# Two-layer conditioned transformer: HGRN, differential and windowed attention, mixture of experts

A Trainium2 kernel in Tile, and a series of changes to it. Each change is traced through the code, then its result is given.

The kernel runs an even layer (four HGRN heads and four differential-attention heads) and an odd layer (windowed attention with sinks), each followed by a routed mixture of experts. `ada_group` computes the modulation of a layer in three groups of 2048 columns and stores them in the DRAM tiles `MOD[0]` and `MOD[1]`; it is a generator, advanced between steps of the mixers. Most weights arrive through `load_raw` into the four-slot `rawp` pool (in `ffn` also into `raw2`), and `split` turns most of them into a high and a low float32r part, which `mm3` multiplies with three matmuls. The constants of `a["const"]` sit in one tile, `ct`, filled by two DMAs: columns 0 to 127 at the start and the rest in `even_mixer`. Tile orders all engines and DMAs from the accesses to each tile, and a tile whose tag has no free slot waits until an earlier tile of that tag is released.

## The inputs

The reference program's inputs, by name, type and shape:

~~~text
x: float32 [1, 512, 1024]
c: float32 [1, 1024]
ctx: float32 [1, 256, 1024]
c_ctx: float32 [1024]
ada_w: float32 [2, 1024, 6144]
ada_b: float32 [2, 6144]
norm_mix_g: float32 [2, 1024]
norm_ffn_g: float32 [2, 1024]
even_w_in: float32 [1, 1024, 4096]
even_w_out: float32 [1, 1024, 1024]
hgrn_lb_logits: float32 [3, 2, 512]
hgrn_onorm_g: float32 [1, 128]
diff_lambda: float32 [1, 4, 64]
diff_subln_g: float32 [1, 128]
odd_w_qkv: float32 [1, 1024, 1536]
odd_w_out: float32 [1, 1024, 1024]
swa_sink: float32 [1, 16]
router_w: float32 [1024, 16]
router_b: float32 [16]
moe_w_gate: float32 [2, 16, 1024, 1024]
moe_w_up: float32 [2, 16, 1024, 1024]
moe_w_down: float32 [2, 16, 1024, 1024]
final_norm_g: float32 [1024]
~~~

## The kernel

This version passes the check below. Parts that the changes do not touch are left out, as marked.

~~~python
from contextlib import ExitStack
import numpy as np
import concourse.bass as bass
import concourse.tile as tile
from concourse import mybir
from concourse.bass import ds
FT = mybir.dt.float32
FR = mybir.dt.float32r
BF = mybir.dt.bfloat16
I32 = mybir.dt.int32
U8 = mybir.dt.uint8
AF = mybir.ActivationFunctionType
OP = mybir.AluOpType
AX = mybir.AxisListType
PSUM = bass.MemoryType.PSUM
DRAM = bass.MemoryType.DRAM
D = 1024
SEQ = 512
CTX = 256
NT = 6
NL = 4
EPS = 1e-6
NE = 16
OVMAX = 12
NRAW = [5, 6]
# ... lines 26 to 37 left out
SLOTS = [slot_plan(2), slot_plan(0)]
def const_arrays():
    c = {}
    p = np.arange(128)
    def rows(v):
        return np.tile(np.asarray(v, np.float64).reshape(1, -1), (128, 1))
# ... lines 44 to 87 left out
def body(tc, a):
    nc = tc.nc
    V, S, G, T = nc.vector, nc.scalar, nc.gpsimd, nc.tensor
    off = const_arrays()[2]
    def row_bc(ap, n, offset=0):
        return bass.AP(tensor=ap.tensor, offset=ap.offset + offset, ap=[[0, 128], [1, n]])
    with ExitStack() as top:
        cp = top.enter_context(tc.tile_pool(name="const", bufs=1))
        dp = top.enter_context(tc.tile_pool(name="dram", bufs=1, space=DRAM))
        rawp = top.enter_context(tc.tile_pool(name="raw", bufs=4))
        wp = top.enter_context(tc.tile_pool(name="wp", bufs=5))
        ct = cp.tile([128, a["const"].shape[1]], FT, name="ct")
        S.dma_start(ct[:, :128], a["const"][:, :128])
        def C(k):
            return ct[:, off[k][0]:off[k][0] + off[k][1]]
        ident = C("ident")
        onesb = cp.tile([128, 128], BF, name="onesb")
        V.memset(onesb, 1.0)
        mhalf = cp.tile([128, 8], FT, name="mhalf")
        V.memset(mhalf, -0.5)
        nbs = [sum(x[1]) for x in SLOTS]
        YD = dp.tile([(max(nbs) + OVMAX) * 128, D], FT, name="YD")
        YC = dp.tile([NT * 128, D], FT, name="YC")
        FD = dp.tile([128, 5 * 768], FT, name="FD")
        MOD = [dp.tile([2, 6 * D], FT, name=f"MOD{i}") for i in range(2)]
        def rstd_of(pool, ss, n, width):
            v = pool.tile([128, n], FT, name="rv")
            V.tensor_scalar(v, ss, 1.0 / width, EPS, OP.mult, OP.add)
            r = pool.tile([128, n], FT, name="rr")
            G.tensor_tensor(r, v, mhalf[:, :n], OP.pow)
            return r
        def load_raw(ap, pool=None):
            shape = list(ap.shape)
            n = int(np.prod(shape[1:]))
            raw = (pool or rawp).tile([128, 2048], FT, name="raw")
            v = raw[:, :n]
            if len(shape) == 3:
                v = v.rearrange("p (a b) -> p a b", a=shape[1])
                nc.sync.dma_start(v, ap)
            else:
                v = v.rearrange("p (a b c) -> p a b c", a=shape[1], b=shape[2])
                for i in range(shape[2]):
                    nc.sync.dma_start(v[:, :, i], ap[:, :, i])
            return v
        def split(raw):
            k, n = raw.shape[1], int(np.prod(raw.shape[2:]))
            step = min(k, 1024 // n)
            out = []
            for k0 in range(0, k, step):
                src = raw[:, k0:k0 + step]
                parts = []
                for x in ("wh", "wl"):
                    t = wp.tile([128, 1024], FR, name=x)[:, :step * n]
                    parts.append(t)
                if len(raw.shape) == 4:
                    v = [x.rearrange("p (k a b) -> p k a b", k=step, a=raw.shape[2]) for x in parts]
                else:
                    v = [x.rearrange("p (k a) -> p k a", k=step) for x in parts]
                S.activation(v[0], src, AF.Copy)
                V.tensor_sub(v[1], src, v[0].bitcast(FT))
                f = [x.rearrange("p (k a) -> p k a", k=step) for x in parts]
                out += [(f[0][:, i], f[1][:, i]) for i in range(step)]
            return out
# ... lines 151 to 156 left out
        def mm3(o, xh, xl, wh, wl, start, stop):
            T.matmul(o, xh, wh, start=start, stop=False)
            T.matmul(o, xh, wl, start=False, stop=False)
            T.matmul(o, xl, wh, start=False, stop=stop)
        def conditioning():
            with tc.tile_pool(name="cnd", bufs=1) as p, tc.tile_pool(name="cndp", bufs=1, space=PSUM) as pp:
                cr = p.tile([16, 128], FT, name="cr")
                S.dma_start(cr[0:8, :], a["c"].rearrange("o (k p) -> (o k) p", p=128))
                S.dma_start(cr[8:16, :], a["c_ctx"].rearrange("(k p) -> k p", p=128))
                ps = pp.tile([128, 16], FT, name="ps")
                T.transpose(ps, cr, ident[:16, :16])
                cT = cp.tile([128, 8, 32], FT, name="cT")
# ... lines 169 to 171 left out
        def ada_group(pool, acc, li, grp, burst=2):
            w = a["ada_w"][li, :, 2048 * grp:2048 * grp + 2048].rearrange("(k p) n -> p k n", p=128)
            p0 = 0 if grp else 64
            gr = pool.tile([128, 512], FT, name="gr", bufs=1)
            br = gr[64 - p0:68 - p0]
            V.memset(gr[p0:p0 + 64], 0.0)
            G.dma_start(br, a["ada_b"][li, 2048 * grp:2048 * grp + 2048].rearrange("(i n) -> i n", i=4))
            if grp != 1:
                g = a["norm_ffn_g" if grp else "norm_mix_g"]
                for i in range(2):
                    G.dma_start(gr[p0 + 32 * i:p0 + 32 * i + 2], bass.AP(tensor=g.tensor, offset=g.offset + li * D + 512 * i,
                                                                         ap=[[0, 2], [1, 512]]))
            raws = [load_raw(w[:, k:k + 1]) for k in range(min(burst, 4))]
            row = pool.tile([128, 512], FT, name="mrow", bufs=1)
            for k in range(8):
                if k % burst == 0:
                    ps = acc()
                raw = raws.pop(0)
                for i in range(4):
                    T.matmul(ps[32 * i:32 * i + 32], cT[:, k], raw[:, 0, 512 * i:512 * i + 512], start=k % burst == 0,
                             stop=k > 1 and k % burst == burst - 1, tile_position=(0, 32 * i))
                if k == 1:
                    for i in range(4):
                        T.matmul(ps[32 * i:32 * i + 32], ident[64 - p0:68 - p0, 64 - p0 + i:65 - p0 + i].to_broadcast([4, 32]), br,
                                 start=False, stop=burst == 2, tile_position=(64 - p0, 32 * i))
                ahead = k + min(burst, 4)
                if ahead < 8:
                    raws.append(load_raw(w[:, ahead:ahead + 1]))
                if k % burst == burst - 1:
                    if k > burst:
                        V.tensor_add(row, row, ps)
                    elif grp == 1 or burst < 8:
                        S.activation(row, ps, AF.Copy)
                    if k < 7:
                        yield
            src = row if burst < 8 else ps
            if grp != 1:
                if src is ps:
                    S.activation(row[64 - p0:128 - p0], src[64 - p0:128 - p0], AF.Copy)
                V.scalar_tensor_tensor(row[p0:p0 + 64], src[p0:p0 + 64], 1.0, gr[p0:p0 + 64], OP.add, OP.mult)
            for i in range(4):
                G.dma_start(MOD[li][:, 2048 * grp + 512 * i:2048 * grp + 512 * i + 512], row[32 * i:32 * i + 2])
            yield
            return row
        def mod_bc(pool, li, part, v, name, bufs=None):
            t = pool.tile([128, D], FT, name=name, bufs=bufs)
            S.dma_start(t, row_bc(MOD[li], D, v * 6 * D + part * D))
            return t
        def normed(wk, x, out=None):
            ss = wk.tile([128, 1], FT, name="ss")
            xn = wk.tile([128, D], FT, name="xn", bufs=2 if out is None else 1)
# ... lines 223 to 227 left out
        def hT_tile(hh, hl, wk, pp, t, x, modT):
# ... lines 229 to 231 left out
            for q in range(2):
                pt = pp.tile([128, 512], FT, name="acc").rearrange("p (a b) -> p a b", a=4)
                h = wk.tile([128, 4, 128], FT, name="hx")
# ... lines 235 to 245 left out
        def ada_first(pool, acc, li, burst=2):
            row = yield from ada_group(pool, acc, li, 0, burst)
            pt = acc()
            for b in range(4):
                T.transpose(pt[:, 128 * b:128 * b + 128], row[:, 128 * b:128 * b + 128], ident)
            modT = cp.tile([128, 16, 2], FT, name=f"modT{li}")
            V.tensor_copy(modT.rearrange("p (i b) v -> p i b v", i=4),
                          pt.rearrange("p (b i r) -> p i b r", b=4, i=4)[:, :, :, :2])
            return modT
        def rope(pool, dst, src, t, n):
            def hv(x):
                return x.rearrange("p (n a b c) -> p n a b c", n=n, a=2, b=2)
            cos = C("cos")[:, 64 * t:64 * t + 64]
            sin = C("sin")[:, 64 * t:64 * t + 64].rearrange("p (a b c) -> p a b c", a=2, b=2)
            t1 = pool.tile([128, 64 * n], FT, name="rp1", bufs=1)
            t2 = pool.tile([128, 64 * n], FT, name="rp2", bufs=1)
# ... lines 262 to 267 left out
        def stacked(pool, q, n):
            qv = q.rearrange("p (n d) -> p n d", n=n)
            qs = pool.tile([128, n, 2, 64], FR, name="qs2")
# ... lines 271 to 273 left out
        def doubled(pool, k, n, bufs=None):
            kv = k if len(k.shape) == 3 else k.rearrange("p (n d) -> p n d", n=n)
            kv = kv[:, :, None, :].to_broadcast([128, n, 2, 64])
            kh, kl = (pool.tile([128, n, 2, 64], FR, name=x, bufs=bufs) for x in ("kh2", "kl2"))
# ... lines 278 to 280 left out
        def y_parts(pool, pt, gain):
            yh = pool.tile([128, 4, 128], FR, name="yh")
            yl = pool.tile([128, 4, 128], FR, name="yl")
# ... lines 284 to 286 left out
        def even_mixer(modT1, streams):
            w_in = a["even_w_in"][0].rearrange("(k p) n -> p k n", p=128)
            with ExitStack() as es:
                hp = es.enter_context(tc.tile_pool(name="eh", bufs=1))
                wc = es.enter_context(tc.tile_pool(name="ec", bufs=2))
                h0 = tc.alloc_tile_pool(name="h0", bufs=1, side="right")
                hh = h0.tile([128, 8, 768], FR, name="hh")
                hl = h0.tile([128, 8, 768], FR, name="hl")
                pq = ExitStack()
                pp = pq.enter_context(tc.tile_pool(name="fp", bufs=5, space=PSUM))
                pb = pq.enter_context(tc.tile_pool(name="fpb", bufs=1, space=PSUM))
                def acc():
                    return pp.tile([128, 512], FT, name="acc")
                def big():
                    return pb.tile([128, 1024], FT, name="big")
                su = ExitStack()
                wu = su.enter_context(tc.tile_pool(name="esu", bufs=1))
                xk = su.enter_context(tc.tile_pool(name="x0", bufs=2))
                lr = wu.tile([24, 128], FT, name="lr", bufs=1)
                S.dma_start(lr, a["hgrn_lb_logits"].rearrange("l d (h p) -> (l d h) p", p=128))
                dl = wu.tile([128, 4, 64], FT, name="dl", bufs=1)
                S.dma_start(dl.rearrange("p a b -> p (a b)"), row_bc(a["diff_lambda"], 256))
                gains = cp.tile([128, 2], FT, name="gains")
                gr_ = wu.tile([2, 128], FT, name="gr_", bufs=1)
# ... lines 311 to 313 left out
                for t in range(NT):
                    x = xk.tile([128, D], FT, name="x", bufs=NT)
# ... lines 316 to 318 left out
                xT = xk.tile([128, 8, 768], FT, name="xT", bufs=1)
# ... lines 320 to 334 left out
                lx = hp.tile([128, 8], FT, name="lx")
                V.tensor_reduce(lx, lv, AX.X, OP.max)
                le = hp.tile([128, 8, 3], FT, name="le")
                V.tensor_tensor(le, lv, lx[:, :, None].to_broadcast([128, 8, 3]), OP.subtract)
                S.activation(le, le, AF.Exp)
                ls = hp.tile([128, 8], FT, name="ls")
                V.tensor_reduce(ls, le, AX.X, OP.add)
                V.reciprocal(ls, ls)
                lb = hp.tile([128, 8], FT, name="lb")
                V.tensor_mul(lb, le[:, :, 0], ls)
                oml = hp.tile([128, 8], FT, name="oml")
# ... lines 346 to 349 left out
                dm = wu.tile([128, 2, 64], FT, name="dm", bufs=1)
                V.tensor_mul(dm, dl[:, 0::2], dl[:, 1::2])
                de = hp.tile([128, 2], FT, name="de")
                V.tensor_reduce(de, dm, AX.X, OP.add)
                S.activation(de, de, AF.Exp)
                nlam = hp.tile([128, 1], FT, name="nlam")
                V.tensor_sub(nlam, de[:, 1:2], de[:, 0:1])
                V.tensor_scalar(nlam, nlam, 1.0, 0.2, OP.mult, OP.subtract)
                modT = finish(ada)
                def b_weights(h):
                    ws = []
                    for kh in range(2):
                        ap = w_in[:, 4 * kh:4 * kh + 4, 2560:4096].rearrange("p k (s c) -> p k s c", s=3)
                        ws += split(load_raw(ap[:, :, :, 128 * h:128 * h + 128]))
                    return ws
                def b_product(ps, k, t, wh, wl):
                    sl = slice(128 * t, 128 * t + 128)
                    mm3(ps[:, :384], hh[:, k, sl], hl[:, k, sl], wh, wl, k == 0, k == 7)
                wsb = {0: b_weights(0)}
                nc.sync.dma_start(ct[:, 128:], a["const"][:, 128:])
                first = [acc() for _ in range(4)]
                for k in range(8):
                    h = xk.tile([128, 768], FT, name="hx")
                    for v, sl in ((0, slice(0, 512)), (1, slice(512, 768))):
                        if (k + v) % 2:
                            S.activation(h[:, sl], xT[:, k, sl], AF.Identity, scale=modT[:, 8 + k, v:v + 1], bias=modT[:, k, v:v + 1])
                        else:
                            V.tensor_scalar(h[:, sl], xT[:, k, sl], modT[:, 8 + k, v:v + 1], modT[:, k, v:v + 1], OP.mult, OP.add)
# ... lines 378 to 383 left out
                def store_y(y, col):
                    G.dma_start(YC[:, col:col + 128].rearrange("(t p) c -> p t c", p=128), y)
                def a_proj(h, out, wk, spill=False):
                    if not spill:
                        out.extend(wk.tile([128, 768], FT, name=n) for n in ("f0", "f1", "f2"))
                    for m in range(3):
                        ws = split(load_raw(w_in[:, :, 512 * m + 128 * h:512 * m + 128 * h + 128]))
                        for s in range(2):
                            sl = slice(384 * s, 384 * s + 384)
                            ps = acc()[:, :384]
                            for k, (wh, wl) in enumerate(ws):
                                mm3(ps, wh, wl, hh[:, k, sl], hl[:, k, sl], k == 0, k == 7)
                            yield
                            f = wk.tile([128, 384], FT, name="sp") if spill else out[m][:, sl]
                            S.activation(f, ps, AF.Sigmoid)
                            if m == 0:
                                V.scalar_tensor_tensor(f, ps, 128.0 ** -0.5, f, OP.mult, OP.mult)
                            else:
                                i = 4 * (m - 1) + h
                                S.activation(f, f, AF.Identity, scale=oml[:, i:i + 1], bias=lb[:, i:i + 1])
# ... lines 404 to 409 left out
                    if not spill:
                        out.extend(wk.tile([128, NT, 128], FT, name=n) for n in ("iv", "gv"))
                    for t in range(NT):
# ... lines 413 to 417 left out
                        if spill:
                            x = wk.tile([128, 384], FT, name="sp")
# ... lines 420 to 427 left out
                def a_fetch(out, wk):
                    out.extend(wk.tile([128, 768], FT, name=n) for n in ("f0", "f1", "f2"))
                    out.extend(wk.tile([128, NT, 128], FT, name=n) for n in ("iv", "gv"))
                    for i, x in enumerate(out):
                        if i < 3:
                            S.dma_start(x, FD[:, 768 * i:768 * i + 768])
                        else:
                            S.dma_start(x, FD[:, 2304:].rearrange("p (t s c) -> p s t c", s=2, c=128)[:, i - 3])
                def level_ap(ar, plane, h, c=None):
                    base = ar[:, plane, 64 * (c or 0):64 * (c or 0) + 1]
                    dims = [[2 * h, (384 if c is None else 32) // h], [768 + h, 2], [1, h]]
                    return bass.AP(tensor=ar.tensor, offset=base.offset, ap=[list(ar.ap[0])] + dims)
                def hgrn(h, q, ff, fb, v, g, y, fill, wk):
                    ar = wk.tile([128, 4, 768], FT, name="ar", bufs=1)
                    KF, KB, QB, QF = (ar[:, i] for i in range(4))
                    S.activation(KF, ff, AF.Identity, scale=-1.0, bias=1.0)
                    S.activation(KB, fb, AF.Identity, scale=-1.0, bias=1.0)
                    V.tensor_mul(QF, q, ff)
                    V.tensor_mul(QB, q, fb)
                    ks = wk.tile([128, 768], FT, name="ks", tag="km", bufs=1)
                    V.tensor_add(ks, KF, KB)
                    sc = wk.tile([128, NT, 128], FT, name="sc", bufs=1)
                    sd = wk.tile([128, NT, 64], FT, name="sd", bufs=1)
                    def halves(key, query):
                        ps = big()
                        for c in range(NT):
                            for i in range(2):
                                T.matmul(ps[64 * i:64 * i + 64, 64 * c:64 * c + 64], key(2 * c + i), query(2 * c + i),
                                         start=True, stop=True, tile_position=(0, 64 * i))
                        return ps[:, :384].rearrange("p (c t) -> p c t", c=NT)
                    def cols(x):
                        return lambda b: x[:, 64 * b:64 * b + 64]
# ... lines 460 to 463 left out
                    for lv_ in range(7):
                        h_ = 1 << lv_
                        km = wk.tile([128, 768], FT, name="km", tag="km", bufs=1)
# ... lines 467 to 483 left out
                        ntf = wk.tile([128, nb], FT, name=f"tf{lv_ % 2}", bufs=1)
                        ntb = wk.tile([128, nb], FT, name=f"tb{lv_ % 2}", bufs=1)
# ... lines 486 to 490 left out
                    for K, tot, order in ((KF, tf, (4, 5, 0, 1, 2, 3)), (KB, tb, (5, 4, 3, 2, 1, 0))):
# ... lines 492 to 495 left out
                        kt = wk.tile([128, NT, 128], FT, name="kt", tag="km", bufs=1)
# ... lines 497 to 505 left out
                        for c, nx in zip(order[:5], order[1:]):
                            s_ = wk.tile([128, 128], FT, name="st", bufs=11)
# ... lines 508 to 526 left out
                    sq = wc.tile([128, 128], FT, name="osq", bufs=1)
                    ss = wc.tile([128, NT], FT, name="oss")
# ... lines 529 to 533 left out
                def b_parts(ps, vt, t):
                    S.activation(vt[:, t], ps[:, 256:384], AF.Copy)
                    if t < NL:
                        qk = wk.tile([128, 256], FT, name="qk", bufs=1)
# ... lines 538 to 549 left out
                def b_scores(qT, kT, t):
                    k0 = 0 if t < NL else 512
                    n = 768 - k0
                    pair = pb.tile([128, 2, 768], FT, name="pair")
                    pf = pair.rearrange("p m n -> p (m n)")
                    for m in range(2):
                        for i in range(2):
                            c0 = 768 * m
                            while c0 < 768 * m + n:
                                c1 = min(768 * m + n, c0 // 512 * 512 + 512)
                                T.matmul(pf[:, c0:c1], qT[:, m, 128 * t:128 * t + 128],
                                         kT[:, m, i, k0 + c0 - 768 * m:k0 + c1 - 768 * m], start=i == 0, stop=i == 1,
                                         skip_group_check=True)
                                c0 = c1
                    mx = wk.tile([128, 2], FT, name="mx")
                    sm = wk.tile([128, 2], FT, name="sm")
                    V.tensor_reduce(mx, pair[:, :, :n], AX.X, OP.max, negate=True)
                    V.tensor_scalar(mx, mx, 0.125, None, OP.mult)
                    ex = wk.tile([128, 2, 768], FT, name="ex")
                    for m in range(2):
                        S.activation(ex[:, m, :n], pair[:, m, :n], AF.Exp, scale=0.125, bias=mx[:, m:m + 1], accum_out=sm[:, m:m + 1])
                    r = wk.tile([128, 2], FT, name="smr")
                    V.reciprocal(r, sm)
                    cc = wk.tile([128, 1], FT, name="cc")
                    V.scalar_tensor_tensor(cc, sm[:, 0:1], r[:, 1:2], nlam, OP.mult, OP.mult)
                    V.scalar_tensor_tensor(ex[:, 0, :n], ex[:, 1, :n], cc[:, 0:1], ex[:, 0, :n], OP.mult, OP.add)
                    return ex, r, k0, n
                def b_at(ex, r, k0, n):
                    at = wk.tile([128, 768], FT, name="at")
                    for j0 in range(0, n, 384):
                        j1 = min(n, j0 + 384)
                        pt = acc()
                        for j in range(j0, j1, 128):
                            T.transpose(pt[:, j - j0:j - j0 + 128], ex[:, 0, j:j + 128], ident)
                        if j0:
                            V.tensor_copy(at[:, j0:j1], pt[:, :j1 - j0])
                        else:
                            S.activation(at[:, j0:j1], pt[:, :j1 - j0], AF.Copy)
                    return at, r, k0, n
                def b_av(at, r, k0, n, vt, y):
# ... lines 590 to 594 left out
                    o = wk.tile([128, 128], FT, name="ob")
                    S.activation(o, po[:, :128], AF.Copy, scale=r[:, 0:1])
                    sq = wc.tile([128, 128], FT, name="osq", bufs=1)
                    ss = wk.tile([128, 1], FT, name="oss")
# ... lines 599 to 601 left out
                def b_out(xs, x_in, acc, wo):
                    ws = [split(load_raw(w_out[:, 4:8, 512 * c:512 * c + 512])) for c in range(2)]
                    yrs = {}
                    def load(t):
                        if t < NT:
                            yrs[t] = wo.tile([128, 512], FT, name="yr")
                            S.dma_start(yrs[t], YC[128 * t:128 * t + 128, 512:])
                            x_in(t)
                    load(0)
                    for t in range(NT):
                        if t % NL == 0:
                            g1 = wo.tile([128, D], FT, name="g1", bufs=1)
                            S.dma_start(g1, row_bc(MOD[0], D, t // NL * 6 * D + 2 * D))
                        load(t + 1)
                        yr = yrs.pop(t)
                        pt = acc().rearrange("p (a b) -> p a b", a=4)
                        for i in range(4):
                            T.transpose(pt[:, i], yr[:, 128 * i:128 * i + 128], ident)
                        yh, yl = y_parts(wo, pt, gains[:, 1:2])
                        for c in range(2):
                            ps = acc()
                            for k, (wh, wl) in enumerate(ws[c]):
                                mm3(ps, yh[:, k], yl[:, k], wh, wl, k == 0, k == 3)
                            yield
                            cs = slice(512 * c, 512 * c + 512)
                            d = wo.tile([128, 512], FT, name="d", bufs=1)
                            V.tensor_mul(d, ps, g1[:, cs])
                            V.tensor_add(xs[t][:, cs], d, xs[t][:, cs])
                with tc.tile_pool(name="eb", bufs=2, reuse_waits="tile") as wk:
                    vts, qTs, kTs, parts, ys = {}, {}, {}, {}, {}
                    last = 4 * NT
                    def proj(j):
# ... lines 634 to 636 left out
                        if t == 0:
                            if h:
                                wsb[h] = b_weights(h)
                            vts[h] = wk.tile([128, NT, 128], FT, name="bv")
# ... lines 641 to 647 left out
                    def turn(j):
                        h, t = divmod(j, NT)
                        if j >= last:
                            return
                        if t == 0:
                            qTs[h] = wk.tile([128, 2, 768], FR, name="qT")
                            kTs[h] = wk.tile([128, 2, 2, 768], FR, name="kT")
                        b_turn(parts.pop(j), qTs[h], kTs[h], t)
                    z = wk.tile([128, 256], FT, name="z", bufs=1)
# ... lines 657 to 660 left out
                    for j in range(1, NT + 1):
                        proj(j)
                        turn(j - 1)
                    gen = a_proj(0, None, wk, True)
                    nxt = b_scores(qTs[0], kTs[0], 0)
                    for j in range(last):
                        h, t = divmod(j, NT)
                        if t == 0:
                            ys[h] = wc.tile([128, NT, 128], FT, name="ya", bufs=1)
                        at = b_at(*nxt)
                        if t == NT - 1:
                            turn(j + NT)
# ... lines 673 to 675 left out
                        if t < NT - 1:
                            turn(j + NT)
                        if j + NT + 1 >= last:
                            next(gen, None)
                            next(gen, None)
                        elif t < NT - 1:
                            proj(j + NT + 1)
# ... lines 683 to 688 left out
                pp = es.enter_context(tc.tile_pool(name="ep", bufs=4, space=PSUM))
                pb = es.enter_context(tc.tile_pool(name="epb", bufs=2, space=PSUM))
                with tc.tile_pool(name="ea", bufs=2, reuse_waits="tile") as wk:
                    masks = hp.tile([128, 6, 64], U8, name="masks")
                    mf = wk.tile([128, 384], FT, name="mf", tag="km", bufs=1)
                    S.dma_start(mf, a["masks"])
                    V.tensor_copy(masks.rearrange("p a b -> p (a b)"), mf)
                    id64 = hp.tile([128, 64], FT, name="id64")
                    V.tensor_add(id64, ident[:, :64], ident[:, 64:])
                    def ada_all():
                        for grp in (1, 2):
                            yield from ada_group(wk, acc, 0, grp)
                        modT1.append((yield from ada_first(wk, acc, 1)))
                    nxt = []
                    a_fetch(nxt, wk)
                    ada = ada_all()
                    fills = []
                    for h in range(4):
                        cur, nxt = nxt, []
                        if h < 3:
                            y = wc.tile([128, NT, 128], FT, name="ya", bufs=1)
                            gen = a_proj(h + 1, nxt, wk)
                        else:
                            finish(ada)
                            h0.release()
                            xs, x_in = streams()
                            wo = tc.alloc_tile_pool(name="wo", bufs=2, side="right")
                            y = wo.tile([128, NT, 128], FT, name="y3", bufs=1)
                            gen = b_out(xs, x_in, acc, wo)
                        def fill():
                            next(gen, None)
                            fills.append(0)
                            if len(fills) > 3:
                                next(ada, None)
# ... lines 723 to 725 left out
                        finish(gen)
                return wo, y, gains
        def project_out(li, nt, w_units, y_of, x_in, xs, acc, wk):
            for c in range(2):
                cs = slice(512 * c, 512 * c + 512)
                ws = [x for kh in range(2) for x in split(w_units(kh, cs))]
                for t in range(nt):
                    if t % NL == 0:
                        g1 = wk.tile([128, 512], FT, name="g1")
# ... lines 735 to 741 left out
                    d = wk.tile([128, 512], FT, name="d", bufs=1)
# ... lines 743 to 746 left out
        def a_out(wo, y3, gain, xs, acc, wk):
            w = a["even_w_out"][0].rearrange("(k p) n -> p k n", p=128)
            ws = [split(load_raw(w[:, :4, 512 * c:512 * c + 512])) for c in range(2)]
            def begin(t):
                yr = wo.tile([128, 512], FT, name="yr")
# ... lines 752 to 758 left out
            for t in range(NT):
# ... lines 760 to 762 left out
                if t % NL == 0:
                    g1 = wo.tile([128, D], FT, name="g1", bufs=1)
                    S.dma_start(g1, row_bc(MOD[0], D, t // NL * 6 * D + 2 * D))
                for c in range(2):
# ... lines 767 to 770 left out
                    d = wk.tile([128, 512], FT, name="d", bufs=1)
# ... lines 772 to 774 left out
        def odd_mixer(xs, combine, modT, yT_pool):
            w = a["odd_w_qkv"][0].rearrange("(k p) n -> p k n", p=128)
            with ExitStack() as es:
                hp = es.enter_context(tc.tile_pool(name="qh", bufs=1))
                kk = hp.tile([128, NT, 256], FT, name="kk")
                vt = hp.tile([128, NT, 256], FT, name="vt")
                h1 = tc.alloc_tile_pool(name="h1", bufs=1, side="right")
                hh = h1.tile([128, 8, 768], FR, name="hh")
                hl = h1.tile([128, 8, 768], FR, name="hl")
                def proj(ws, t, pp):
                    ps = pp.tile([128, 512], FT, name="acc")
# ... lines 786 to 789 left out
                def weights(c):
                    return [x for kh in range(2) for x in split(load_raw(w[:, 4 * kh:4 * kh + 4, 512 * c:512 * c + 512]))]
                with tc.tile_pool(name="qpp", bufs=4, space=PSUM) as pp:
                    with tc.tile_pool(name="qc", bufs=2) as wk:
# ... lines 794 to 805 left out
                    qp_ = es.enter_context(tc.tile_pool(name="qq", bufs=1))
                    qq = qp_.tile([128, NL, 1024], FT, name="qq")
                    with tc.tile_pool(name="qr", bufs=2) as wk:
# ... lines 809 to 814 left out
                wk = es.enter_context(tc.tile_pool(name="qk", bufs=2))
                pp = es.enter_context(tc.tile_pool(name="qp", bufs=3, space=PSUM))
                pv = es.enter_context(tc.tile_pool(name="qpv", bufs=1, space=PSUM))
                sel = wk.tile([4, 2, 2, 64], FT, name="sel", bufs=1)
                V.tensor_copy(sel, ident[:4, :4].rearrange("p (j i) -> p j i", j=2)[:, :, :, None].to_broadcast([4, 2, 2, 64]))
                pb = es.enter_context(tc.tile_pool(name="qpb", bufs=2, space=PSUM))
                wlo = wk.tile([128, 128], BF, name="wlo", bufs=1)
                whi = wk.tile([128, 128], BF, name="whi", bufs=1)
                idb = wk.tile([128, 128], BF, name="idb", bufs=1)
                for t_, k_ in ((wlo, "wlo"), (whi, "whi"), (idb, "ident")):
                    V.tensor_copy(t_, C(k_))
                sink = wk.tile([128, 16], FT, name="sink", bufs=1)
                S.dma_start(sink, row_bc(a["swa_sink"], 16))
                nsink = wk.tile([128, 16], FT, name="nsink", bufs=1)
                V.tensor_scalar(nsink, sink, -1.0, None, OP.mult)
                kTs, qTs, soft = {}, {}, {}
                def acc():
                    return pp.tile([128, 512], FT, name="acc")
                def keys(G, b):
                    if b == 0:
                        kTs[G] = wk.tile([128, 2, 768], FR, name="kT")
                    for i, x in enumerate(doubled(wk, kk[:, 3 * b:3 * b + 3, 64 * G:64 * G + 64], 3, 1)):
                        pt = acc()
                        for t in range(3):
                            T.transpose(pt[:, 128 * t:128 * t + 128], x[:, t].rearrange("p b d -> p (b d)"), ident)
                        S.activation(kTs[G][:, i, 384 * b:384 * b + 384], pt[:, :384], AF.Copy)
                def queries(u):
                    G, t = divmod(u, NL)
                    qs = stacked(wk, qq[:, t, 256 * G:256 * G + 256], 4)
                    pt = acc()
                    for i in range(4):
                        T.transpose(pt[:, 128 * i:128 * i + 128], qs[:, i].rearrange("p b d -> p (b d)"), ident)
                    qTs[u] = wk.tile([128, 4, 128], FR, name="qT")
                    S.activation(qTs[u], pt.rearrange("p (a b) -> p a b", a=4), AF.Copy)
                def span(u):
                    t = u % NL
                    return max(t - 1, 0), min(t + 1, NL - 1)
                def scores(u, i):
# ... lines 853 to 857 left out
                    if i == 0:
                        soft[u] = [wk.tile([128, 4], FT, name="mx", bufs=3), wk.tile([128, 4], FT, name="sm", bufs=3), []]
                    mx, sm, ex = soft[u]
                    ps = pb.tile([128, 1024], FT, name="big")
# ... lines 862 to 874 left out
                    e = wk.tile([128, 640], FT, name="ex", bufs=8)
# ... lines 876 to 884 left out
                def spread(u):
                    pt = acc()
                    T.transpose(pt[:4, :128], soft[u][1], ident)
                    rt = wk.tile([4, 128], FT, name="rt", bufs=1)
                    S.activation(rt, pt[:4, :128], AF.Copy)
                    pr = acc()
                    for j in range(2):
                        T.matmul(pr[:, 128 * j:128 * j + 128], sel[:, j].rearrange("p a b -> p (a b)"), rt, start=True, stop=True)
                    rb = wk.tile([128, 256], FT, name="rb", bufs=1)
                    S.activation(rb, pr[:, :256], AF.Copy)
                    return rb
                def ada_all():
                    for grp in (1, 2):
                        yield from ada_group(wk, acc, 1, grp)
                ada = ada_all()
# ... lines 900 to 905 left out
                for u in range(4 * NL):
                    G, t = divmod(u, NL)
                    b0, b1 = span(u)
                    blocks = [4, 5] + list(range(b0, b1 + 1))
                    nk = len(blocks)
                    ex = soft[u][2]
                    po = pv.tile([128, 2, 128], FT, name="po")
                    ats = []
                    for j in range(nk + 2):
                        if j < nk:
# ... lines 916 to 918 left out
                            at = wk.tile([128, 512], FT, name="at", bufs=4)
# ... lines 920 to 941 left out
        def ffn(li, nt, xs, keep, project, after_project, before_loop):
            order, nblk = SLOTS[li]
            NB = sum(nblk)
            wg, wu, wd = (a[n][li] for n in ("moe_w_gate", "moe_w_up", "moe_w_down"))
            H = dp.tile([nt * 128, D], FT, name=f"H{li}")
            sh = [128, nt, 16]
            dsi = [keep.tile([128, nt], I32, name=f"dsi{li}{c}") for c in range(2)]
            with ExitStack() as es:
                kp = es.enter_context(tc.tile_pool(name=f"mk_{li}", bufs=1))
                psum = es.enter_context(tc.tile_pool(name=f"mps{li}", bufs=6, space=PSUM))
                def tp(shape):
                    return psum.tile(shape, FT, name="tp", bufs=2)
                def acc():
                    return psum.tile([128, 512], FT, name="acc")
                NBT = NB + OVMAX
                esi = kp.tile([128, 16], I32, name="esi")
                eoi = kp.tile([128, 16], I32, name="eoi")
                nov = kp.tile([128, 1], I32, name="nov")
                rowi = kp.tile([128, NBT], I32, name="rowi")
                roww = kp.tile([128, NBT], FT, name="roww")
                x0 = [keep.tile([128, 8, 128], FR, name=x + str(li), tag=x) for x in ("xh0", "xl0")]
                def fetch(ix, other=False):
                    xg = keep.tile([128, D], FT, name=f"xg{li}", tag="xl0") if other else kp.tile([128, D], FT, name="xg")
                    G.indirect_dma_start(out=xg, out_offset=None, in_=H[:, :], in_offset=bass.IndirectOffsetOnAxis(ap=ix, axis=0))
                    return xg
                in_loop = False
                units = [0]
                def unit(ap):
                    units[0] += 1
                    return split(load_raw(ap, rawp if units[0] % (4 + NRAW[li]) < 4 and not in_loop else raw2))
# ... lines 972 to 976 left out
                def parts(pt, oh, ol):
                    S.activation(oh, pt, AF.Copy)
                    V.tensor_sub(ol, pt, oh.bitcast(FT))
                def run(slots):
                    late = {}
                    def at(step, pe, fn):
                        late.setdefault((step, pe), []).append(fn)
                    def do(step, pe):
                        for fn in late.pop((step, pe), []):
                            fn()
                    def gather(blk, b, first, step):
                        def get():
# ... lines 989 to 992 left out
                            ix = wk.tile([128, 1], I32, name="ix")
                            sw = wk.tile([128, 1], FT, name="sw")
# ... lines 995 to 998 left out
                        def turn(q):
                            if q == 0:
                                for x in ("xh", "xl"):
                                    blk[x] = wk.tile([128, 8, 128], FR, name=x, bufs=max(nblk) + 1)
                            blk["pt"] = transpose4(blk["xg"][:, 512 * q:512 * q + 512])
                        def store(q):
                            parts(blk["pt"], *(blk[x][:, 4 * q:4 * q + 4] for x in ("xh", "xl")))
# ... lines 1006 to 1020 left out
                    def hidden(blk, c, step):
                        pg, pu = blk["ps"]
                        def vec():
                            if c == 0:
                                blk["h"] = [wk.tile([128, 8, 128], FR, name=x, bufs=max(nblk)) for x in ("hh", "hl")]
                            sg = wk.tile([128, 512], FT, name="sg")
                            S.activation(sg, pg, AF.Silu)
                            V.tensor_mul(sg, sg, pu)
                            blk["sg"] = sg
                        def turn():
                            blk["pt"] = transpose4(blk["sg"])
                        at(step, False, vec)
                        at(step, True, turn)
                        at(step + 1, False, lambda: parts(blk["pt"], *(x[:, 4 * c:4 * c + 4] for x in blk["h"])))
                    def result(blk, step):
                        po = blk["ps"]
                        def vec():
                            y = wk.tile([128, D], FT, name="y", bufs=1)
# ... lines 1039 to 1088 left out
                with ExitStack() as rs:
                    hp = rs.enter_context(tc.tile_pool(name=f"rh{li}", bufs=2))
                    rp = rs.enter_context(tc.tile_pool(name=f"rt{li}", bufs=1))
                    warm = rp.tile([128, 1], FT, name="warm")
                    S.activation(warm, mhalf[:, 0:1], AF.Sigmoid)
                    trib = rp.tile([128, 128], BF, name="trib")
                    V.tensor_copy(trib, C("tri"))
                    M = rp.tile([128, nt + 1, 16], BF, name="M")
                    V.memset(M[:, nt], 0.0)
                    val = rp.tile([128, 2, nt, 5], BF, name="val")
# ... lines 1099 to 1101 left out
                    rw = rp.tile([128, 8, 16], FT, name="rw")
                    S.dma_start(rw, a["router_w"].rearrange("(k p) e -> p k e", p=128))
                    rb = rp.tile([128, 16], FT, name="rb")
                    S.dma_start(rb, row_bc(a["router_b"], 16))
                    lg = tp(sh)
                    def logits(t, h):
                        for q in range(2):
                            hT = hp.tile([128, 4, 128], FT, name="hT")
# ... lines 1110 to 1117 left out
                    for t in project(acc, hp):
# ... lines 1119 to 1121 left out
                        ss = hp.tile([128, 1], FT, name="ss")
                        h = hp.tile([128, D], FT, name="h", bufs=3)
# ... lines 1124 to 1134 left out
                    raw2 = tc.alloc_tile_pool(name=f"mr{li}", bufs=NRAW[li], side="right", reuse_waits="tile")
                    es.callback(raw2.release)
                    n_ = [0]
                    def tl(shape, dt=FT, hold=False):
                        n_[0] += 1
                        n = int(np.prod(shape[1:]))
                        if n == 256:
                            return rp.tile(shape, dt, name="q3", bufs=3)
                        if n in (16 * nt, 96) and not hold:
                            return rp.tile(shape, dt, name="s8", bufs=8)
                        return rp.tile(shape, dt, name=f"r{n_[0]}")
                    def tt(x, y, op, shape=sh):
                        o = tl(shape)
                        V.tensor_tensor(o, x, y, op)
                        return o
                    def red(x, op, shape, o=None):
                        o = tl(shape) if o is None else o
                        V.tensor_reduce(o, x, AX.X, op)
                        return o
                    def stt(x, s, y, op0, op1, shape, hold=False):
                        o = tl(shape, hold=hold)
                        V.scalar_tensor_tensor(o, x, s, y, op0, op1)
                        return o
# ... lines 1158 to 1206 left out
                    ix = kp.tile([128, 1], I32, name="ix0")
# ... lines 1208 to 1212 left out
                    def inner(x):
                        return x[:, None, :].to_broadcast(q3)
                    def outer(x):
                        return x[:, :, None].to_broadcast(q3)
# ... lines 1217 to 1265 left out
                    ge = hp.tile(n3, FT, name="ge", tag="h", bufs=3)
                    V.tensor_tensor(ge, dv[:, :, None].to_broadcast(n3), C("cut")[:, None, :NBT + 1].to_broadcast(n3), OP.is_ge)
                    ohb = hp.tile([128, 2 * nt, NBT], FT, name="ohb", tag="h", bufs=3)
                    V.tensor_tensor(ohb, ge[:, :, :NBT], ge[:, :, 1:], OP.subtract)
                    row = stt(red(ge, OP.add, [128, 2 * nt]), -128.0, dv, OP.mult, OP.add, [128, 2 * nt])
                    ohr = hp.tile([128, 2 * nt, 128], BF, name="ohr", tag="h", bufs=3)
# ... lines 1272 to 1274 left out
                    pv = hp.tile(n4, BF, name="pv", tag="h", bufs=3)
# ... lines 1276 to 1284 left out
                wk = es.enter_context(tc.tile_pool(name=f"mw{li}", bufs=2, reuse_waits="tile"))
# ... lines 1286 to 1288 left out
                for v in range(nt // NL + (nt % NL > 0)):
                    g2.append(keep.tile([128, D], FT, name=f"g2{li}{v}", tag=("xh0", "xl0")[v]))
# ... lines 1291 to 1298 left out
            def combine(t, wk):
                ys = []
                for c in range(2):
                    y = wk.tile([128, D], FT, name=f"yg{c}")
# ... lines 1303 to 1312 left out
        def x_src(t):
            return xv[t] if t < NL else cv[t - NL]
        dbg = a.get("dbg")
        def dump(name, n):
            if dbg is not None and name in dbg:
                for t in range(n):
                    nc.sync.dma_start(dbg[name][128 * t:128 * t + 128, :], xs[t])
        modT1, xcp, yTp = [], [], []
        xs = [None] * NT
        def streams():
            xp = tc.alloc_tile_pool(name="xs", bufs=1, side="right")
            top.callback(xp.release)
            xcp.append(tc.alloc_tile_pool(name="xc", bufs=1, side="right"))
            for t in range(NT):
                xs[t] = (xp if t < NL else xcp[0]).tile([128, D], FT, name=f"xs{t}")
            return xs, lambda t: S.dma_start(xs[t], x_src(t))
        wo, y3, gains = even_mixer(modT1, streams)
        keep = top.enter_context(tc.tile_pool(name="keep", bufs=1))
        def tiles(t):
            return slice(128 * t, 128 * t + 128)
        def y_of(yT):
            def f(wk, t, q):
                yh = wk.tile([128, 4, 128], FR, name="yh")
                yl = wk.tile([128, 4, 128], FR, name="yl")
# ... lines 1337 to 1343 left out
        def yT_pool():
            dump("x2_0", NT)
            xcp[0].release()
            yTp.append(tc.alloc_tile_pool(name="yT", bufs=1, side="right"))
            yTp.append(yTp[0].tile([128, 8, 512], FT, name="yT"))
# ... lines 1349 to 1355 left out
        with tc.tile_pool(name="fin", bufs=2) as wk:
            fg = wk.tile([128, D], FT, name="fg", bufs=1)
            S.dma_start(fg, row_bc(a["final_norm_g"], D))
            for t in range(NL):
                combine1(t, wk)
                ss = wk.tile([128, 1], FT, name="fss")
                o = wk.tile([128, D], FT, name="fo")
# ... lines 1363 to 1366 left out
_INS = ["x", "c", "ctx", "c_ctx", "ada_w", "ada_b", "norm_mix_g", "norm_ffn_g", "even_w_in", "even_w_out",
        "hgrn_lb_logits", "hgrn_onorm_g", "diff_lambda", "diff_subln_g", "odd_w_qkv", "odd_w_out", "swa_sink",
        "router_w", "router_b", "moe_w_gate", "moe_w_up", "moe_w_down", "final_norm_g"]
def kernel(**inputs):
# ... lines 1371 to 1375 left out
    for name, v in [(n, inputs[n]) for n in _INS] + [("const", consts), ("masks", masks)]:
        v = np.ascontiguousarray(v)
        arrays[f"in_{name}_dram"] = v
        a[name] = nc.dram_tensor(f"in_{name}_dram", v.shape, mybir.dt.from_np(v.dtype), kind="ExternalInput").ap()
    a["out"] = nc.dram_tensor("out_0_dram", (1, SEQ, D), FT, kind="ExternalOutput").ap()
# ... lines 1381 to 1385 left out
~~~

## The check

Each version is built for the chip and then run in the instruction-level simulator with its race detector on. The run must end, and the outputs must be finite and agree with the reference within bounds. A version can fail by a data race (a PSUM bank conflict among them), a semaphore race, a deadlock, NaN or inf, wrong values, a read of memory that it has not written, or a refusal by the build. The simulator fills memory that was never written with NaN and refuses most reads of bytes that still belong to an earlier tile. Tile gives a tile its slot at its first write; tiles of one tag take their slots in the order in which the code first writes them, while other ready work may be reordered; a deadlock over slots is found when the kernel is built.

## Change 1, to the kernel above

~~~diff
--- before.py
+++ after.py
@@ -601,19 +601,13 @@
                     V.tensor_scalar(y, o, rs[:, 0:1], None, OP.mult)
                 def b_out(xs, x_in, acc, wo):
                     ws = [split(load_raw(w_out[:, 4:8, 512 * c:512 * c + 512])) for c in range(2)]
-                    yrs = {}
-                    def load(t):
-                        if t < NT:
-                            yrs[t] = wo.tile([128, 512], FT, name="yr")
-                            S.dma_start(yrs[t], YC[128 * t:128 * t + 128, 512:])
-                            x_in(t)
-                    load(0)
                     for t in range(NT):
                         if t % NL == 0:
                             g1 = wo.tile([128, D], FT, name="g1", bufs=1)
                             S.dma_start(g1, row_bc(MOD[0], D, t // NL * 6 * D + 2 * D))
-                        load(t + 1)
-                        yr = yrs.pop(t)
+                        yr = wo.tile([128, 512], FT, name="yr")
+                        S.dma_start(yr, YC[128 * t:128 * t + 128, 512:])
+                        x_in(t)
                         pt = acc().rearrange("p (a b) -> p a b", a=4)
                         for i in range(4):
                             T.transpose(pt[:, i], yr[:, 128 * i:128 * i + 128], ident)
~~~

The change removes the one-step lookahead in `b_out`, so each pass of the `t` loop loads its own `yr` tile from `YC` and calls `x_in(t)` just before the transposes. Two things are to be checked: whether every `xs[t]` is filled by `x_in(t)` before `V.tensor_add` reads it, and whether each new `yr` tile gets its slot only after the transposes of the tile that held it.

`streams` returns `x_in` as `lambda t: S.dma_start(xs[t], x_src(t))`, and the loop `for t in range(NT)` calls it once for each t from 0 to 5. Inside `b_out` the tile `xs[t]` is read only by `V.tensor_add(xs[t][:, cs], d, xs[t][:, cs])`, twice per pass, once for each `c`. Both adds are coded after `x_in(t)` in the same pass, so Tile records a read-after-write edge from that DMA to each add. Every `xs` tile is filled before it is read.

Pool `wo` has `bufs=2`, and `yr` names no other count, so the DMA into `yr` of pass t + 2 needs the slot of pass t. That tile has one writer, its own DMA, and four readers, the `T.transpose(pt[:, i], yr[...], ident)` of pass t, all coded two passes earlier. These need `ident` and an `acc` slot, and no later `yr`. The one-slot `g1` is rewritten at t = 4 and waits for the multiplies of pass 3, whose inputs also come from earlier loads. No wait points forward.

Verdict: it passes the check.

Result: the version passed the check.

## Change 2, on top of change 1

~~~diff
--- before.py
+++ after.py
@@ -186,14 +186,14 @@
             for k in range(8):
                 if k % burst == 0:
                     ps = acc()
+                if k == 0:
+                    for i in range(4):
+                        T.matmul(ps[32 * i:32 * i + 32], ident[64 - p0:68 - p0, 64 - p0 + i:65 - p0 + i].to_broadcast([4, 32]), br, start=True, stop=False,
+                                 tile_position=(64 - p0, 32 * i))
                 raw = raws.pop(0)
                 for i in range(4):
-                    T.matmul(ps[32 * i:32 * i + 32], cT[:, k], raw[:, 0, 512 * i:512 * i + 512], start=k % burst == 0,
-                             stop=k > 1 and k % burst == burst - 1, tile_position=(0, 32 * i))
-                if k == 1:
-                    for i in range(4):
-                        T.matmul(ps[32 * i:32 * i + 32], ident[64 - p0:68 - p0, 64 - p0 + i:65 - p0 + i].to_broadcast([4, 32]), br,
-                                 start=False, stop=burst == 2, tile_position=(64 - p0, 32 * i))
+                    T.matmul(ps[32 * i:32 * i + 32], cT[:, k], raw[:, 0, 512 * i:512 * i + 512], start=k > 0 and k % burst == 0,
+                             stop=k % burst == burst - 1, tile_position=(0, 32 * i))
                 ahead = k + min(burst, 4)
                 if ahead < 8:
                     raws.append(load_raw(w[:, ahead:ahead + 1]))
@@ -400,7 +400,7 @@
                                 V.scalar_tensor_tensor(f, ps, 128.0 ** -0.5, f, OP.mult, OP.mult)
                             else:
                                 i = 4 * (m - 1) + h
-                                S.activation(f, f, AF.Identity, scale=oml[:, i:i + 1], bias=lb[:, i:i + 1])
+                                V.tensor_scalar(f, f, oml[:, i:i + 1], lb[:, i:i + 1], OP.mult, OP.add)
                             if spill:
                                 G.dma_start(FD[:, 768 * m + 384 * s:768 * m + 384 * s + 384], f)
                     ws = []
@@ -662,13 +662,10 @@
                         if t == 0:
                             ys[h] = wc.tile([128, NT, 128], FT, name="ya", bufs=1)
                         at = b_at(*nxt)
-                        if t == NT - 1:
-                            turn(j + NT)
+                        turn(j + NT)
                         if j + 1 < last:
                             h_, t_ = divmod(j + 1, NT)
                             nxt = b_scores(qTs[h_], kTs[h_], t_)
-                        if t < NT - 1:
-                            turn(j + NT)
                         if j + NT + 1 >= last:
                             next(gen, None)
                             next(gen, None)
@@ -693,10 +690,9 @@
                         for grp in (1, 2):
                             yield from ada_group(wk, acc, 0, grp)
                         modT1.append((yield from ada_first(wk, acc, 1)))
+                    ada = ada_all()
                     nxt = []
                     a_fetch(nxt, wk)
-                    ada = ada_all()
-                    fills = []
                     for h in range(4):
                         cur, nxt = nxt, []
                         if h < 3:
@@ -711,9 +707,7 @@
                             gen = b_out(xs, x_in, acc, wo)
                         def fill():
                             next(gen, None)
-                            fills.append(0)
-                            if len(fills) > 3:
-                                next(ada, None)
+                            next(ada, None)
                         hgrn(h, *cur, y, fill, wk)
                         if h < 3:
                             store_y(y, 128 * h)
~~~

The change puts the bias matmuls of `ada_group` first, moves one scaling to VectorE, calls `turn(j + NT)` always before `b_scores`, and advances `ada` from the first `fill`. Two things are to be checked: whether the `br` matmuls with `start=True` cover all of `ps` that `k == 0` accumulates onto, and whether `turn(j + NT)` finds its `parts` entry and free `qT` and `kT` slots.

The four bias matmuls take `br`, four rows of 512 written by one DMA, and write `ps[32 * i:32 * i + 32]` for i = 0 to 3: 128 partitions by 512 columns, all of `ps`. The Trainium skill's PSUM page says a first matmul clears the written-bits of its bank on the quadrants it writes and overwrites. Each i is one quadrant, so no slice disturbs another. The `k == 0` weight matmuls carry `start=False` and address the same slices, so every element they add to holds its bias.

`turn(j + NT)` now precedes `b_scores`, which neither adds to nor pops `parts`, so the entry it pops is unchanged. A new `qT` and `kT` appear at j = 0, 6 and 12; at j = 18, `turn(24)` returns because `last` is 24. At j = 6h, head h + 1 needs the slot of head h - 1, whose last `b_scores` was coded at j = 6h - 2. Two slots suffice.

`V.tensor_scalar` computes the same `f * oml + lb`, and creating `ada` earlier runs nothing until its first `next`. The three extra early `next` calls hold little: at a yield of `ada_group` at most two of the four `rawp` slots wait in `raws`, the printed lines of `a_proj` give each raw tile straight to `split`, and `ps` has been read by then, so no `acc` slot is held.

Verdict: it passes the check.

Result: the version passed the check.

## Change 3, on top of change 2

~~~diff
--- before.py
+++ after.py
@@ -366,7 +366,6 @@
                     sl = slice(128 * t, 128 * t + 128)
                     mm3(ps[:, :384], hh[:, k, sl], hl[:, k, sl], wh, wl, k == 0, k == 7)
                 wsb = {0: b_weights(0)}
-                nc.sync.dma_start(ct[:, 128:], a["const"][:, 128:])
                 first = [acc() for _ in range(4)]
                 for k in range(8):
                     h = xk.tile([128, 768], FT, name="hx")
@@ -440,8 +439,8 @@
                 def hgrn(h, q, ff, fb, v, g, y, fill, wk):
                     ar = wk.tile([128, 4, 768], FT, name="ar", bufs=1)
                     KF, KB, QB, QF = (ar[:, i] for i in range(4))
-                    S.activation(KF, ff, AF.Identity, scale=-1.0, bias=1.0)
-                    S.activation(KB, fb, AF.Identity, scale=-1.0, bias=1.0)
+                    V.tensor_scalar(KF, ff, -1.0, 1.0, OP.mult, OP.add)
+                    V.tensor_scalar(KB, fb, -1.0, 1.0, OP.mult, OP.add)
                     V.tensor_mul(QF, q, ff)
                     V.tensor_mul(QB, q, fb)
                     ks = wk.tile([128, 768], FT, name="ks", tag="km", bufs=1)
@@ -881,10 +880,7 @@
                     rb = wk.tile([128, 256], FT, name="rb", bufs=1)
                     S.activation(rb, pr[:, :256], AF.Copy)
                     return rb
-                def ada_all():
-                    for grp in (1, 2):
-                        yield from ada_group(wk, acc, 1, grp)
-                ada = ada_all()
+                ada = ada_group(wk, acc, 1, 2)
                 keys(0, 0)
                 keys(0, 1)
                 queries(0)
~~~

The change deletes the load of `ct[:, 128:]`, computes `KF` and `KB` with `V.tensor_scalar`, and makes `ada` in `odd_mixer` run `ada_group` for group 2 only. Two things are to be checked: whether every column of `ct` read through `C` is written before its read, and whether columns 2048 to 4095 of `MOD[1]` are written before any load reads them.

With the second load gone, the only printed write of `ct` is `S.dma_start(ct[:, :128], a["const"][:, :128])`. `ident` is 128 columns wide, as `ident[:, :64]` and `ident[:, 64:]` show, and the transposes behind `modT` read it before the deleted line's place, so it takes up all of that load. `C("cos")`, `C("sin")`, `C("tri")`, `C("wlo")` and `C("cut")` lie further right. `rope` and `V.tensor_copy(trib, C("tri"))` thus read columns of `ct` that nothing has written.

`ada_group` writes `MOD[li]` at `2048 * grp`. For layer 1, `ada_first` runs group 0 and `ada = ada_group(wk, acc, 1, 2)` runs group 2, so columns 2048 to 4095 get no printed writer. They hold parts 2 and 3, and part 2 is the mixer gate. This is a second fault.

The first is met first: `ffn` copies `C("tri")` in layer 0, and `odd_mixer` copies `C("wlo")` ahead of creating `ada`, while layer 1's gate is needed only when that mixer's output is projected. The version reads unwritten bytes of `ct`.

Verdict: it reads memory that it has not written, or goes out of bounds.

Result: the version read memory that it had not written, or went out of bounds.

~~~text
RuntimeError: Attempt to read data for sbuf tensor ct_66 (id: 6) accessed memory that's uninitialized
~~~

## Change 4, to the kernel above

~~~diff
--- before.py
+++ after.py
@@ -400,7 +400,7 @@
                                 V.scalar_tensor_tensor(f, ps, 128.0 ** -0.5, f, OP.mult, OP.mult)
                             else:
                                 i = 4 * (m - 1) + h
-                                S.activation(f, f, AF.Identity, scale=oml[:, i:i + 1], bias=lb[:, i:i + 1])
+                                V.tensor_scalar(f, f, oml[:, i:i + 1], lb[:, i:i + 1], OP.mult, OP.add)
                             if spill:
                                 G.dma_start(FD[:, 768 * m + 384 * s:768 * m + 384 * s + 384], f)
                     ws = []
@@ -440,8 +440,8 @@
                 def hgrn(h, q, ff, fb, v, g, y, fill, wk):
                     ar = wk.tile([128, 4, 768], FT, name="ar", bufs=1)
                     KF, KB, QB, QF = (ar[:, i] for i in range(4))
-                    S.activation(KF, ff, AF.Identity, scale=-1.0, bias=1.0)
-                    S.activation(KB, fb, AF.Identity, scale=-1.0, bias=1.0)
+                    V.tensor_scalar(KF, ff, -1.0, 1.0, OP.mult, OP.add)
+                    V.tensor_scalar(KB, fb, -1.0, 1.0, OP.mult, OP.add)
                     V.tensor_mul(QF, q, ff)
                     V.tensor_mul(QB, q, fb)
                     ks = wk.tile([128, 768], FT, name="ks", tag="km", bufs=1)
@@ -668,13 +668,10 @@
                         if t == 0:
                             ys[h] = wc.tile([128, NT, 128], FT, name="ya", bufs=1)
                         at = b_at(*nxt)
-                        if t == NT - 1:
-                            turn(j + NT)
+                        turn(j + NT)
                         if j + 1 < last:
                             h_, t_ = divmod(j + 1, NT)
                             nxt = b_scores(qTs[h_], kTs[h_], t_)
-                        if t < NT - 1:
-                            turn(j + NT)
                         if j + NT + 1 >= last:
                             next(gen, None)
                             next(gen, None)
@@ -699,10 +696,9 @@
                         for grp in (1, 2):
                             yield from ada_group(wk, acc, 0, grp)
                         modT1.append((yield from ada_first(wk, acc, 1)))
+                    ada = ada_all()
                     nxt = []
                     a_fetch(nxt, wk)
-                    ada = ada_all()
-                    fills = []
                     for h in range(4):
                         cur, nxt = nxt, []
                         if h < 3:
@@ -717,9 +713,7 @@
                             gen = b_out(xs, x_in, acc, wo)
                         def fill():
                             next(gen, None)
-                            fills.append(0)
-                            if len(fills) > 3:
-                                next(ada, None)
+                            next(ada, None)
                         hgrn(h, *cur, y, fill, wk)
                         if h < 3:
                             store_y(y, 128 * h)
@@ -893,10 +887,7 @@
                     rb = wk.tile([128, 256], FT, name="rb", bufs=1)
                     S.activation(rb, pr[:, :256], AF.Copy)
                     return rb
-                def ada_all():
-                    for grp in (1, 2):
-                        yield from ada_group(wk, acc, 1, grp)
-                ada = ada_all()
+                ada = ada_group(wk, acc, 1, 2)
                 keys(0, 0)
                 keys(0, 1)
                 queries(0)
~~~

The change moves three affine steps to VectorE, calls `turn(j + NT)` always before `b_scores`, advances `ada` from the first `fill`, and runs only group 2 of `ada_group` in `odd_mixer`. Two things are to be checked: whether the `rawp` and `acc` slots `ada_group` takes during the early `fill` calls can be freed, and whether every part of `MOD[1]` that is read has been written.

With `burst=2`, `ada_group` loads two raw tiles, then one more per k. At its first yield, after k = 1, the tiles for k = 2 and 3 wait in `raws`: two of the four `rawp` slots. `a_proj`, in its printed lines, passes each raw tile straight to `split`, whose reads are coded at once, so the other two slots rotate. The `ps` of a burst is read by `S.activation` or `V.tensor_add` before the yield, so no `acc` slot is held across it. Starting `ada` three fills sooner blocks nothing.

`MOD[1]` has 6 * 1024 = 6144 columns per row, and `ada_group` writes the 2048 at `2048 * grp`. Layer 1's group 0 comes from `ada_first(wk, acc, 1)`. `odd_mixer` now creates `ada_group(wk, acc, 1, 2)` alone, which writes columns 4096 to 6143. Columns 2048 to 4095, parts 2 and 3, lose their writer.

Part 2, at `2 * D`, is the gate that `b_out` loads into `g1` for layer 0; layer 1's output projection needs the same part of `MOD[1]` for its 128 by 512 `g1`. That load finds never-written DRAM, which the simulator holds as NaN.

Verdict: it produces NaN or inf.

Result: the version produced NaN or inf.

~~~text
NonfiniteError: MOD1_76 has 65536 nan elements, 100%
~~~
